# A change to a kernel

A Trainium2 kernel in Tile. Each change is traced through the code before it is run; then its result is given, and at the end why.

## The inputs

From the reference program:

~~~python
D_MODEL = 1024
BATCH = 1
SEQ = 2048
DEPTH = 1
DEC_BATCH = 1
DEC_SEQ = 32
PAST_LEN = 256
CHUNK = 64
N_PREV_CHUNKS = 8
BAND_CHUNKS = N_PREV_CHUNKS + 1
MIX_WIDTH = D_MODEL
A_WIDTH = MIX_WIDTH // 2
A_HEAD_DIM = 64
A_HEADS = A_WIDTH // A_HEAD_DIM
MAX_REL = 128
N_REL = 2 * MAX_REL + 1
B_WIDTH = MIX_WIDTH - A_WIDTH
B_HEAD_DIM = 64
B_HEADS = B_WIDTH // (2 * B_HEAD_DIM)
B_V_DIM = 2 * B_HEAD_DIM
ROPE_THETA = 500000.0
ROPE_DIM = B_HEAD_DIM // 4
EPS = 1e-6
Q_BLOCK = 128
IN_COLS = 4 * A_WIDTH + 4 * B_WIDTH
IN_SPLITS = tuple(int(v) for v in np.cumsum([A_WIDTH] * 4 + [B_WIDTH] * 4)[:-1])
kernel_name = "hybrid_chunkband_diffattn_stream_step"
_drawn_inputs = setup_inputs
def setup_inputs(seed: int = 0) -> dict:
    key = jax.random.key(seed)
    ks = jax.random.split(key, 17)
    a_keep = min(N_PREV_CHUNKS * CHUNK, PAST_LEN)
    nrm = lambda k, shape, sc: jax.random.normal(k, shape, jnp.float32) * sc
    return {
        'x_prompt': nrm(ks[0], (BATCH, SEQ, D_MODEL), 1.0),
        'x_sample': nrm(ks[1], (DEC_BATCH, DEC_SEQ, D_MODEL), 1.0),
        'cache_a_k': nrm(ks[2], (DEPTH, DEC_BATCH, a_keep, A_HEADS, A_HEAD_DIM), 1.0),
        'cache_a_v': nrm(ks[3], (DEPTH, DEC_BATCH, a_keep, A_HEADS, A_HEAD_DIM), 1.0),
        'cache_b_k': nrm(ks[4], (DEPTH, DEC_BATCH, PAST_LEN, B_HEADS, 2, B_HEAD_DIM), 1.0),
        'cache_b_v': nrm(ks[5], (DEPTH, DEC_BATCH, PAST_LEN, B_HEADS, B_V_DIM), 1.0),
        'norm_gain': 1.0 + nrm(ks[6], (DEPTH, D_MODEL), 0.05),
        'w_in': nrm(ks[7], (DEPTH, D_MODEL, IN_COLS), D_MODEL ** -0.5),
        'w_out': nrm(ks[8], (DEPTH, MIX_WIDTH, D_MODEL), MIX_WIDTH ** -0.5),
        'rel_bias': nrm(ks[9], (DEPTH, A_HEADS, N_REL), 0.1),
        'lambda_q1': nrm(ks[10], (DEPTH, B_HEAD_DIM), 0.1),
        'lambda_k1': nrm(ks[11], (DEPTH, B_HEAD_DIM), 0.1),
        'lambda_q2': nrm(ks[12], (DEPTH, B_HEAD_DIM), 0.1),
        'lambda_k2': nrm(ks[13], (DEPTH, B_HEAD_DIM), 0.1),
        'subln_gain': 1.0 + nrm(ks[14], (DEPTH, B_V_DIM), 0.05),
        'final_gain': 1.0 + nrm(ks[15], (D_MODEL,), 0.05),
    }
def setup_inputs(seed=0):
    import zlib
    import numpy as np
    out = dict(_drawn_inputs(seed))
    spreads = {}
    factors = {'rel_bias': 21.615, 'lambda_q1': 8.0, 'subln_gain': 3.574, 'lambda_q2': 3.622}
    for name, (base, spread) in spreads.items():
        noise = np.random.default_rng([zlib.crc32(name.encode()), seed]).standard_normal(out[name].shape)
        drawn = base * np.exp(spread * noise) if base else spread * noise
        out[name] = __import__('jax').numpy.asarray(drawn.astype(out[name].dtype))
    for name, factor in factors.items():
        out[name] = (out[name] * factor).astype(out[name].dtype)
    return out
~~~

## The kernel

This version passes the check below.

~~~python
from contextlib import ExitStack
import concourse.bass as bass
import concourse.tile as tile
from concourse import mybir
from concourse.masks import make_identity
from concourse._compat import with_exitstack
F32 = mybir.dt.float32
F32R = mybir.dt.float32r
AF = mybir.ActivationFunctionType
ALU = mybir.AluOpType
AX = mybir.AxisListType
P = 128
D = 1024
SEQ = 2048
NS = 32
PAST = 256
KT = D // P
NT = SEQ // P
NCH = NT // 2
EPS = 1e-6
LAMBDA_INIT = 0.2
NEG = -1.0e30
BAND = 640
SK = PAST + NS
@with_exitstack
def hybrid_step(
    ctx: ExitStack,
    tc: tile.TileContext,
    x_p: bass.AP,
    x_s: bass.AP,
    cak: bass.AP,
    cav: bass.AP,
    cbk: bass.AP,
    cbv: bass.AP,
    norm_gain: bass.AP,
    w_in: bass.AP,
    w_out: bass.AP,
    bias_p: bass.AP,
    bias_s: bass.AP,
    lams: bass.AP,
    subln: bass.AP,
    final_gain: bass.AP,
    rope_c: bass.AP,
    rope_s: bass.AP,
    y_p: bass.AP,
    y_s: bass.AP,
    akp: bass.AP,
    avp: bass.AP,
    bkp: bass.AP,
    bvp: bass.AP,
    aks: bass.AP,
    avs: bass.AP,
    bks: bass.AP,
    bvs: bass.AP,
):
    nc = tc.nc
    PE, DVE, ACT, POOL, SP = nc.tensor, nc.vector, nc.scalar, nc.gpsimd, nc.sync
    x_pv = x_p.rearrange("b s d -> (b s) d")
    x_sv = x_s.rearrange("b s d -> (b s) d")
    y_pv = y_p.rearrange("b s d -> (b s) d")
    y_sv = y_s.rearrange("b s d -> (b s) d")
    cakv = cak.rearrange("l b s h e -> (l b s) (h e)")
    cavv = cav.rearrange("l b s h e -> (l b s) (h e)")
    cbkv = cbk.rearrange("l b s h m e -> (l b s) (h m e)")
    cbvv = cbv.rearrange("l b s h e -> (l b s) (h e)")
    akpv = akp.rearrange("l b s h e -> (l b s) (h e)")
    avpv = avp.rearrange("l b s h e -> (l b s) (h e)")
    bkpv = bkp.rearrange("l b s h m e -> (l b s) (h m e)")
    bvpv = bvp.rearrange("l b s h e -> (l b s) (h e)")
    aksv = aks.rearrange("l b s h e -> (l b s) (h e)")
    avsv = avs.rearrange("l b s h e -> (l b s) (h e)")
    bksv = bks.rearrange("l b s h m e -> (l b s) (h m e)")
    bvsv = bvs.rearrange("l b s h e -> (l b s) (h e)")
    const = ctx.enter_context(tc.tile_pool(name="const", bufs=1))
    pool = ctx.enter_context(tc.tile_pool(name="work", bufs=2))
    psum = ctx.enter_context(tc.tile_pool(name="ps", bufs=1, space=bass.MemoryType.PSUM))
    dram = ctx.enter_context(tc.tile_pool(name="scratch", bufs=1, space=bass.MemoryType.DRAM))
    def e_tile(name):
        return pool.tile([P, 512], F32, name=name, tag="e", bufs=13)
    def big_tile(name):
        return pool.tile([P, 1024], F32, name=name, tag="big", bufs=3)
    def st_tile(name, n, bufs=4):
        return pool.tile([P, n], F32, name=name, tag=name, bufs=bufs)
    def s_psum():
        return psum.tile([P, 2, 512], F32, name="s_ps", tag="s", bufs=2)
    def t_psum():
        return psum.tile([P, 512], F32, name="t_ps", tag="t", bufs=2)
    def o_psum():
        return psum.tile([P, 512], F32, name="o_ps", tag="o", bufs=1)
    def z_psum():
        return psum.tile([P, 512], F32, name="z_ps", tag="z", bufs=1)
    ACT.preload_act_table_set("natural_log_exp_and_others")
    ident = const.tile([P, P], F32, name="ident")
    make_identity(nc, ident)
    onesd = const.tile([P, P], F32, name="onesd")
    DVE.memset(onesd, 1.0 / P)
    eps_t = const.tile([P, 1], F32, name="eps_t")
    DVE.memset(eps_t, EPS)
    one_t = const.tile([P, 1], F32, name="one_t")
    DVE.memset(one_t, 1.0)
    ropec = const.tile([P, NT + 1, 16], F32, name="ropec")
    ropes = const.tile([P, NT + 1, 16], F32, name="ropes")
    gcol = const.tile([P, 1], F32, name="gcol")
    nlam = const.tile([P, 1], F32, name="nlam")
    bsm = const.tile([NS, 2, SK], F32, name="bsm")
    hTs = const.tile([P, KT, 2 * NS], F32R, name="hTs")
    oTs = const.tile([P, KT, 2 * NS], F32R, name="oTs")
    qh = [const.tile([P, 2, 256], F32R, name=f"qh{i}") for i in range(2)]
    ql = [const.tile([P, 2, 256], F32R, name=f"ql{i}") for i in range(2)]
    for t in ql:
        POOL.memset(t[64:128, 0, :].bitcast(F32), 0.0)
        POOL.memset(t[0:64, 1, :].bitcast(F32), 0.0)
    p3h = [const.tile([P, 5, P], F32R, name=f"p3h{i}") for i in range(2)]
    p3l = [const.tile([P, 5, P], F32R, name=f"p3l{i}") for i in range(2)]
    for t in p3h + p3l:
        POOL.memset(t[:, 0, :].bitcast(F32), 0.0)
        POOL.memset(t[:, 4, :].bitcast(F32), 0.0)
    qzs = const.tile([P, 2, NS], F32, name="qzs")
    POOL.memset(qzs, 0.0)
    hT_d = [dram.tile([P, 2, KT, P], F32R, name=f"hTd{t}", tag=f"hTd{t}") for t in range(NT)]
    oT_d = [dram.tile([P, 2, KT, P], F32R, name=f"oTd{t}", tag=f"oTd{t}") for t in range(NT)]
    def small_loads():
        SP.dma_start(out=ropec, in_=rope_c)
        SP.dma_start(out=ropes, in_=rope_s)
        SP.dma_start(out=gcol, in_=subln)
        DVE.tensor_scalar(gcol, gcol, 1.0 - LAMBDA_INIT, 0.0, ALU.mult, ALU.add)
        lt = e_tile("lt")
        lv = lt[:, 0:256].rearrange("p (a e) -> p a e", a=4)
        SP.dma_start(out=lt[:, 0:256], in_=lams.broadcast_to([P, 256]))
        lp = lt[:, 256:384].rearrange("p (a e) -> p a e", a=2)
        DVE.tensor_tensor(lp, lv[:, 0:4:2, :], lv[:, 1:4:2, :], ALU.mult)
        ls = st_tile("ls", 2, 1)
        DVE.tensor_reduce(ls, lp, AX.X, ALU.add)
        le = st_tile("le", 2, 1)
        ACT.activation(le, ls, AF.Exp)
        DVE.scalar_tensor_tensor(nlam, le[:, 1:2], LAMBDA_INIT, le[:, 0:1], ALU.subtract, ALU.subtract)
        SP.dma_start(out=aksv[0:PAST - NS, :], in_=cakv[NS:PAST, :])
        SP.dma_start(out=avsv[0:PAST - NS, :], in_=cavv[NS:PAST, :])
    def load_w(wsrc, tags=("whi", "wlo")):
        his, los = [], []
        for k in range(KT):
            raw = pool.tile([P, 512], F32, name="wraw", tag="wraw", bufs=2)
            SP.dma_start(out=raw, in_=wsrc[k])
            hi = pool.tile([P, 512], F32R, name="whi", tag=tags[0], bufs=9)
            lo = pool.tile([P, 512], F32R, name="wlo", tag=tags[1], bufs=9)
            POOL.tensor_scalar(hi, raw, 1.0, 0.0, ALU.mult, ALU.add)
            POOL.tensor_tensor(lo, raw, hi.bitcast(F32), ALU.subtract)
            his.append(hi)
            los.append(lo)
        return his, los
    def rstd_of(ss, n, rows=P, newton=True):
        v = st_tile("rv", 1)
        DVE.tensor_scalar(v[0:rows], ss[0:rows], 1.0 / n, EPS, ALU.mult, ALU.add)
        ln = st_tile("rln", 1)
        ACT.activation(ln[0:rows], v[0:rows], AF.Ln)
        r = st_tile("rr", 1)
        ACT.activation(r[0:rows], ln[0:rows], AF.Exp, scale=-0.5)
        q = st_tile("rq", 1)
        DVE.scalar_tensor_tensor(q[0:rows], r[0:rows], r[0:rows, 0:1], v[0:rows], ALU.mult, ALU.mult)
        DVE.tensor_scalar(q[0:rows], q[0:rows], -0.5, 1.5, ALU.mult, ALU.add)
        r2 = st_tile("rr2", 1)
        DVE.tensor_tensor(r2[0:rows], r[0:rows], q[0:rows], ALU.mult)
        return r2
    def norm_rows(src, rows, gain_t, junk):
        xt = big_tile("xt")
        SP.dma_start(out=xt[0:rows], in_=src)
        ss = st_tile("ss0", 1)
        ACT.activation(junk[0:rows], xt[0:rows], AF.Square, accum_out=ss[0:rows])
        r = rstd_of(ss, D, rows)
        DVE.scalar_tensor_tensor(xt[0:rows], xt[0:rows], r[0:rows, 0:1], gain_t[0:rows], ALU.mult, ALU.mult)
        return xt
    def ht_tile():
        return pool.tile([P, 2, KT, P], F32R, name="hT", tag="hT", bufs=3)
    def make_hT(t, gain_t):
        hT = ht_tile()
        h = norm_rows(x_pv[t * P:(t + 1) * P, :], P, gain_t, hT[:, 1].rearrange("p k t -> p (k t)"))
        for g in range(2):
            tp = t_psum()
            for j in range(4):
                k = 4 * g + j
                PE.transpose(out=tp[:, j * P:(j + 1) * P], in_=h[:, k * P:(k + 1) * P], identity=ident)
            tv = tp.rearrange("p (k t) -> p k t", k=4)
            ACT.copy(out=hT[:, 0, 4 * g:4 * g + 4, :], in_=tv)
            DVE.tensor_tensor(hT[:, 1, 4 * g:4 * g + 4, :], tv, hT[:, 0, 4 * g:4 * g + 4, :].bitcast(F32), ALU.subtract)
        SP.dma_start(out=hT_d[t].bitcast(F32), in_=hT.bitcast(F32))
        return hT
    def make_hTs(gain_t):
        h = norm_rows(x_sv, NS, gain_t, ht_tile()[:, 1].rearrange("p k t -> p (k t)"))
        tp = t_psum()
        for k in range(KT):
            PE.transpose(out=tp[:, k * NS:(k + 1) * NS], in_=h[0:NS, k * P:(k + 1) * P], identity=ident[0:NS, 0:NS])
        tv = tp[:, 0:KT * NS].rearrange("p (k t) -> p k t", k=KT)
        ACT.copy(out=hTs[:, :, 0:NS], in_=tv)
        DVE.tensor_tensor(hTs[:, :, NS:2 * NS], tv, hTs[:, :, 0:NS].bitcast(F32), ALU.subtract)
    def load_T(src):
        hT = ht_tile()
        SP.dma_start(out=hT[:, 0].bitcast(F32), in_=src[:, 0].bitcast(F32))
        SP.dma_start(out=hT[:, 1].bitcast(F32), in_=src[:, 1].bitcast(F32))
        return hT
    def project(hT, W, zp):
        his, los = W
        for k in range(KT):
            PE.matmul(zp, hT[:, 0, k, :], his[k], start=(k == 0), stop=False)
            PE.matmul(zp, hT[:, 0, k, :], los[k], start=False, stop=False)
            PE.matmul(zp, hT[:, 1, k, :], his[k], start=False, stop=(k == KT - 1))
    def project_s(T, W, zp):
        his, los = W
        for k in range(KT):
            PE.matmul(zp[0:2 * NS], T[:, k, :], his[k], start=(k == 0), stop=False)
            PE.matmul(zp[0:2 * NS], T[:, k, :], los[k], start=False, stop=(k == KT - 1))
    def rope(zv, ct, st, rows, n):
        ta = pool.tile([P, 2, 4, 16], F32, name="ropet", tag="ropet", bufs=2)
        tb = pool.tile([P, 2, 4, 16], F32, name="ropeu", tag="ropeu", bufs=2)
        tav, tbv = ta[0:rows, 0:n], tb[0:rows, 0:n]
        sh = [rows, n, 4, 16]
        DVE.tensor_tensor(tav, zv[:, :, :, 0:16], ct.unsqueeze(2).broadcast_to(sh), ALU.mult)
        sh = [rows, n, 4, 8]
        DVE.tensor_tensor(tbv[:, :, :, 0:8], zv[:, :, :, 8:16], st[:, :, 0:8].unsqueeze(2).broadcast_to(sh), ALU.mult)
        DVE.tensor_tensor(tbv[:, :, :, 8:16], zv[:, :, :, 0:8], st[:, :, 8:16].unsqueeze(2).broadcast_to(sh), ALU.mult)
        DVE.tensor_tensor(zv[:, :, :, 0:16], tav, tbv, ALU.add)
    def silu(g, rows, n):
        gt_full = pool.tile([P, 2, P], F32, name="gate", tag="gate", bufs=2)
        ga_full = pool.tile([P, 2, P], F32, name="gabs", tag="gabs", bufs=1)
        gt, ga = gt_full[0:rows, 0:n], ga_full[0:rows, 0:n]
        ACT.activation(ga, g, AF.Abs)
        ACT.activation(ga, ga, AF.Exp, scale=-1.0)
        ACT.activation(ga, ga, AF.Ln, bias=one_t[0:rows])
        DVE.scalar_tensor_tensor(ga, g, 0.0, ga, ALU.min, ALU.subtract)
        ACT.activation(ga, ga, AF.Exp)
        POOL.tensor_tensor(gt, g, ga, ALU.mult)
        return gt_full
    parity = [0]
    def chunk_qkv(u, isB, c, hTs2, W):
        z = pool.tile([P, 2, 512], F32, name="z", tag="z", bufs=2)
        for tt in range(2):
            zp = z_psum()
            project(hTs2[tt], W, zp)
            ACT.copy(out=z[:, tt, :], in_=zp)
        i = u % 4
        if isB:
            zr = z[:, :, 0:256].rearrange("p t (g e) -> p t g e", g=4)
            rope(zr, ropec[:, 2 * c:2 * c + 2, :], ropes[:, 2 * c:2 * c + 2, :], P, 2)
        for tt in range(2):
            t = 2 * c + tt
            if isB:
                SP.dma_start(out=bkpv[t * P:(t + 1) * P, i * P:(i + 1) * P], in_=z[:, tt, 128:256])
                SP.dma_start(out=bvpv[t * P:(t + 1) * P, i * P:(i + 1) * P], in_=z[:, tt, 256:384])
            elif t >= 12:
                r0 = (t - 12) * P
                SP.dma_start(out=akpv[r0:r0 + P, i * P:(i + 1) * P], in_=z[:, tt, 128:256])
                SP.dma_start(out=avpv[r0:r0 + P, i * P:(i + 1) * P], in_=z[:, tt, 256:384])
        tp = t_psum()
        for tt in range(2):
            PE.transpose(out=tp[:, tt * P:(tt + 1) * P], in_=z[:, tt, 128:256], identity=ident)
            PE.transpose(out=tp[:, 256 + tt * P:256 + (tt + 1) * P], in_=z[:, tt, 0:128], identity=ident)
        ks = pool.tile([P, 2, 256], F32R, name="ks", tag="ks", bufs=9)
        tk, tq = tp[:, 0:256], tp[:, 256:512]
        par = parity[0]
        parity[0] ^= 1
        QH, QL = qh[par], ql[par]
        lo_, hi_ = slice(0, 64), slice(64, 128)
        ACT.copy(out=ks[lo_, 0, :], in_=tk[lo_])
        ACT.copy(out=ks[hi_, 1, :], in_=tk[hi_])
        DVE.tensor_tensor(ks[hi_, 0, :], tk[lo_], ks[lo_, 0, :].bitcast(F32), ALU.subtract)
        DVE.tensor_tensor(ks[lo_, 1, :], tk[hi_], ks[hi_, 1, :].bitcast(F32), ALU.subtract)
        ACT.activation(QH[lo_, 0, :], tq[lo_], AF.Copy, scale=0.125)
        ACT.activation(QH[hi_, 0, :], tq[lo_], AF.Copy, scale=0.125)
        ACT.activation(QH[lo_, 1, :], tq[hi_], AF.Copy, scale=0.125)
        ACT.activation(QH[hi_, 1, :], tq[hi_], AF.Copy, scale=0.125)
        DVE.scalar_tensor_tensor(QL[lo_, 0, :], tq[lo_], 0.125, QH[lo_, 0, :].bitcast(F32), ALU.mult, ALU.subtract)
        DVE.scalar_tensor_tensor(QL[hi_, 1, :], tq[hi_], 0.125, QH[hi_, 1, :].bitcast(F32), ALU.mult, ALU.subtract)
        vt = pool.tile([P, 2, 2, P], F32R, name="vt", tag="vt", bufs=9)
        zv = z[:, :, 256:384]
        if isB:
            vh, vl = vt[:, :, 0, :], vt[:, :, 1, :]
            POOL.tensor_scalar(vh, zv, 1.0, 0.0, ALU.mult, ALU.add)
            DVE.tensor_tensor(vl, zv, vh.bitcast(F32), ALU.subtract)
        else:
            for m in range(2):
                src = zv[:, :, 64 * m:64 * m + 64]
                vh = vt[:, :, m, 64 * m:64 * m + 64]
                vl = vt[:, :, m, 64 - 64 * m:128 - 64 * m]
                POOL.tensor_scalar(vh, src, 1.0, 0.0, ALU.mult, ALU.add)
                DVE.tensor_tensor(vl, src, vh.bitcast(F32), ALU.subtract)
        gate = silu(z[:, :, 384:512], P, 2)
        return ks, vt, QH, QL, gate
    def qk(sp_ap, QH, QL, ks, m, tt):
        qs = slice(tt * P, (tt + 1) * P)
        PE.matmul(sp_ap, QH[:, m, qs], ks[:, m, :], start=True, stop=False)
        PE.matmul(sp_ap, QL[:, m, qs], ks[:, m, :], start=False, stop=True)
    p3n = [0]
    def split_p(blocks, kind):
        tp = t_psum()
        for i, b in enumerate(blocks):
            PE.transpose(out=tp[:, i * P:(i + 1) * P], in_=b, identity=ident)
        if kind == "full":
            ph = pool.tile([P, 512], F32R, name="ph", tag="ph", bufs=2)
            pl = pool.tile([P, 512], F32R, name="pl", tag="pl", bufs=2)
            ACT.copy(out=ph, in_=tp)
            DVE.tensor_tensor(pl, tp, ph.bitcast(F32), ALU.subtract)
            return [(t[:, 0:256], t[:, 256:512]) for t in (ph, pl)]
        j = p3n[0]
        p3n[0] ^= 1
        ph, pl = p3h[j], p3l[j]
        tv = tp[:, 0:384].rearrange("p (b t) -> p b t", b=3)
        ACT.copy(out=ph[:, 1:4, :], in_=tv)
        DVE.tensor_tensor(pl[:, 1:4, :], tv, ph[:, 1:4, :].bitcast(F32), ALU.subtract)
        if kind == "diag":
            return [(t[:, 1:3, :], t[:, 0:4:3, :]) for t in (ph, pl)]
        return [(t[:, 1:5:3, :], t[:, 2:4, :]) for t in (ph, pl)]
    def finish_o(u, c, gate, o_src, isB):
        gp = t_psum()
        for tt in range(2):
            PE.transpose(out=gp[:, tt * P:(tt + 1) * P], in_=gate[:, tt, :], identity=ident)
        og = pool.tile([P, 256], F32, name="og", tag="og", bufs=2)
        DVE.tensor_tensor(og, o_src, gp[:, 0:256], ALU.mult)
        oT = pool.tile([P, 2, 256], F32R, name="oT", tag="oT", bufs=2)
        ACT.copy(out=oT[:, 0, :], in_=og)
        POOL.tensor_tensor(oT[:, 1, :], og, oT[:, 0, :].bitcast(F32), ALU.subtract)
        for tt in range(2):
            SP.dma_start(out=oT_d[2 * c + tt][:, :, u, :].bitcast(F32), in_=oT[:, :, tt * P:(tt + 1) * P].bitcast(F32))
    def subnorm(ob, n):
        sq = pool.tile([P, 256], F32, name="sq", tag="sq", bufs=1)
        op, vp = ob[:, 0:n], ob[:, 256:256 + n]
        ACT.activation(sq[:, 0:n], op, AF.Square)
        PE.matmul(vp, onesd, sq[:, 0:n], start=True, stop=True)
        rs = pool.tile([P, 256], F32, name="rs", tag="rs", bufs=1)
        ACT.activation(rs[:, 0:n], vp, AF.Ln, bias=eps_t)
        ACT.activation(rs[:, 0:n], rs[:, 0:n], AF.Exp, scale=-0.5)
        on = pool.tile([P, 256], F32, name="on", tag="on", bufs=1)
        DVE.scalar_tensor_tensor(on[:, 0:n], op, gcol[:, 0:1], rs[:, 0:n], ALU.mult, ALU.mult)
        return on
    def softmax_diff(nb, nmx, sm, rows=P):
        a = st_tile("da", 8, 3)
        av = a.rearrange("p (m b) -> p m b", m=2)[0:rows, :, 0:nb]
        r = st_tile("dr", 2)
        if nb == 1:
            DVE.reciprocal(av, sm)
            DVE.tensor_scalar(av[:, 1], av[:, 1], nlam[0:rows, 0:1], 0.0, ALU.mult, ALU.add)
            return av
        nm = st_tile("dn", 2)
        DVE.tensor_reduce(nm[0:rows], nmx, AX.X, ALU.min)
        f = st_tile("df", 8)
        fv = f.rearrange("p (m b) -> p m b", m=2)[0:rows, :, 0:nb]
        DVE.tensor_tensor(fv, nm[0:rows].unsqueeze(2).broadcast_to([rows, 2, nb]), nmx, ALU.subtract)
        ACT.activation(fv, fv, AF.Exp)
        fs = st_tile("dfs", 8)
        fsv = fs.rearrange("p (m b) -> p m b", m=2)[0:rows, :, 0:nb]
        DVE.tensor_tensor(fsv, fv, sm, ALU.mult)
        DVE.tensor_reduce(r[0:rows], fsv, AX.X, ALU.add)
        DVE.reciprocal(r[0:rows], r[0:rows])
        DVE.tensor_scalar(r[0:rows, 1:2], r[0:rows, 1:2], nlam[0:rows, 0:1], 0.0, ALU.mult, ALU.add)
        DVE.tensor_tensor(av, fv, r[0:rows].unsqueeze(2).broadcast_to([rows, 2, nb]), ALU.mult)
        return av
    def attn_b(u, c, kss, vts, QH, QL, gate):
        attn = []
        vts = list(vts)
        for tt in range(2):
            t = 2 * c + tt
            nk = (t + 1) * P
            nb = (nk + 511) // 512
            nmx = st_tile("nmx", 8, 3).rearrange("p (m b) -> p m b", m=2)
            sm = st_tile("sm", 8, 3).rearrange("p (m b) -> p m b", m=2)
            es = []
            for b in range(nb):
                w = min(512, nk - b * 512)
                sp = s_psum()
                for m in range(2):
                    for j in range((w + 255) // 256):
                        qk(sp[:, m, j * 256:(j + 1) * 256], QH, QL, kss[2 * b + j], m, tt)
                if b == nb - 1:
                    DVE.memset(sp[0:64, :, w - 64:w], NEG)
                DVE.tensor_reduce(nmx[:, :, b], sp[:, :, 0:w], AX.X, ALU.max, negate=True)
                eb = []
                for m in range(2):
                    e = e_tile("e")
                    ACT.activation(e[:, 0:w], sp[:, m, 0:w], AF.Exp, bias=nmx[:, m, b:b + 1], accum_out=sm[:, m, b:b + 1])
                    eb.append(e)
                es.append((eb, w))
            av = softmax_diff(nb, nmx[:, :, 0:nb], sm[:, :, 0:nb])
            row = []
            for b, (eb, w) in enumerate(es):
                POOL.tensor_scalar(eb[0][:, 0:w], eb[0][:, 0:w], av[:, 0, b:b + 1], 0.0, ALU.mult, ALU.add)
                DVE.scalar_tensor_tensor(eb[1][:, 0:w], eb[1][:, 0:w], av[:, 1, b:b + 1], eb[0][:, 0:w], ALU.mult, ALU.add)
                row.append(eb[1])
            attn.append(row)
        yield
        def blk(tt, kt):
            return attn[tt][kt // 4][:, (kt % 4) * P:(kt % 4 + 1) * P]
        op = o_psum()
        for kp in range(c + 1):
            k0, k1 = 2 * kp, 2 * kp + 1
            if kp < c:
                pts = split_p([blk(0, k0), blk(1, k0), blk(0, k1), blk(1, k1)], "full")
            else:
                pts = split_p([blk(0, k0), blk(1, k0), blk(1, k1)], "diag")
            for kk in range(2):
                first, last = (kp == 0 and kk == 0), (kp == c and kk == 1)
                vh, vl = vts[kp][:, kk, 0, :], vts[kp][:, kk, 1, :]
                PE.matmul(op[:, 0:256], vh, pts[0][kk], start=first, stop=False)
                PE.matmul(op[:, 0:256], vl, pts[0][kk], start=False, stop=False)
                PE.matmul(op[:, 0:256], vh, pts[1][kk], start=False, stop=last)
        on = subnorm(op, 256)
        finish_o(u, c, gate, on, True)
    def attn_a(u, c, kss, vts, QH, QL, gate, bias):
        c0 = max(0, c - 2)
        vts = list(vts)
        rows = {}
        for m in range(2):
            for tt in range(2):
                t = 2 * c + tt
                k0 = max(0, t - 4)
                w = (t - k0 + 1) * P
                s0 = (k0 - 2 * c0) * P
                b0 = (k0 - t + 4) * P
                sp = s_psum().rearrange("p a b -> p (a b)")
                for cc in range(c0, c + 1):
                    o = (cc - c0) * 256
                    qk(sp[:, o:o + 256], QH, QL, kss[cc], m, tt)
                nmx = st_tile("nma", 1, 6)
                e = big_tile("ea")
                ev = e[:, 0:w]
                mx = st_tile("mxa", 1, 6)
                DVE.tensor_tensor_reduce(ev, sp[:, s0:s0 + w], bias[:, m, b0:b0 + w], 1.0, NEG, ALU.add, ALU.max, mx)
                DVE.tensor_scalar(nmx, mx, -1.0, 0.0, ALU.mult, ALU.add)
                sm = st_tile("sma", 1, 6)
                ACT.activation(ev, ev, AF.Exp, bias=nmx, accum_out=sm)
                DVE.reciprocal(sm, sm)
                POOL.tensor_scalar(ev, ev, sm[:, 0:1], 0.0, ALU.mult, ALU.add)
                rows[m, tt] = (e, k0)
        yield
        op = o_psum()
        for m in range(2):
            def blk(tt, kt):
                e, k0 = rows[m, tt]
                return e[:, (kt - k0) * P:(kt - k0 + 1) * P]
            oc = slice(m * 256, (m + 1) * 256)
            for cc in range(c0, c + 1):
                k0, k1 = 2 * cc, 2 * cc + 1
                if cc == c:
                    pts = split_p([blk(0, k0), blk(1, k0), blk(1, k1)], "diag")
                elif cc == c - 2:
                    pts = split_p([blk(0, k0), blk(0, k1), blk(1, k1)], "first")
                else:
                    pts = split_p([blk(0, k0), blk(1, k0), blk(0, k1), blk(1, k1)], "full")
                for kk in range(2):
                    first, last = (cc == c0 and kk == 0), (cc == c and kk == 1)
                    v = vts[cc][:, kk, m, :]
                    PE.matmul(op[:, oc], v, pts[0][kk], start=first, stop=False)
                    PE.matmul(op[:, oc], v, pts[1][kk], start=False, stop=last)
        ot = pool.tile([P, 256], F32, name="on", tag="on", bufs=1)
        lo_, hi_ = slice(0, 64), slice(64, 128)
        ACT.copy(out=ot[lo_], in_=op[hi_, 0:256])
        ACT.copy(out=ot[hi_], in_=op[lo_, 256:512])
        DVE.tensor_tensor(ot[lo_], op[lo_, 0:256], ot[lo_], ALU.add)
        DVE.tensor_tensor(ot[hi_], op[hi_, 256:512], ot[hi_], ALU.add)
        finish_o(u, c, gate, ot, False)
    def sample_unit(u, isB, W):
        i = u % 4
        cols = slice(i * P, (i + 1) * P)
        ck, cv = (cbkv, cbvv) if isB else (cakv, cavv)
        kv = e_tile("kvs").rearrange("p (a t e) -> p a t e", a=2, t=2)
        SP.dma_start(out=kv[:, 0], in_=ck[:, cols].rearrange("(t p) e -> p t e", p=P))
        SP.dma_start(out=kv[:, 1], in_=cv[:, cols].rearrange("(t p) e -> p t e", p=P))
        if not isB:
            SP.dma_start(out=bsm, in_=bias_s[:, 2 * i:2 * i + 2, :])
        zp = z_psum()
        project_s(hTs, W, zp)
        zs = e_tile("zs")
        ACT.copy(out=zs[0:NS], in_=zp[NS:2 * NS])
        DVE.tensor_tensor(zs[0:NS], zp[0:NS], zs[0:NS], ALU.add)
        if isB:
            rope(zs[0:NS, 0:256].rearrange("p (t g e) -> p t g e", t=1, g=4), ropec[0:NS, NT:NT + 1, :], ropes[0:NS, NT:NT + 1, :], NS, 1)
            SP.dma_start(out=bksv[:, cols], in_=zs[0:NS, 128:256])
            SP.dma_start(out=bvsv[:, cols], in_=zs[0:NS, 256:384])
        else:
            SP.dma_start(out=aksv[PAST - NS:PAST, cols], in_=zs[0:NS, 128:256])
            SP.dma_start(out=avsv[PAST - NS:PAST, cols], in_=zs[0:NS, 256:384])
        gate = silu(zs[0:NS, 384:512].rearrange("p (t e) -> p t e", t=1), NS, 1)
        yield
        tp = t_psum()
        for j in range(2):
            PE.transpose(out=tp[:, j * P:(j + 1) * P], in_=kv[:, 0, j, :], identity=ident)
        PE.transpose(out=tp[:, 256:288], in_=zs[0:NS, 128:256], identity=ident[0:NS, 0:NS])
        PE.transpose(out=tp[:, 288:320], in_=zs[0:NS, 0:128], identity=ident[0:NS, 0:NS])
        PE.transpose(out=tp[:, 320:352], in_=gate[0:NS, 0, :], identity=ident[0:NS, 0:NS])
        kT = e_tile("kTs")
        ACT.copy(out=kT[:, 0:SK], in_=tp[:, 0:SK])
        ACT.copy(out=kT[:, SK:SK + NS], in_=tp[:, 320:352])
        ACT.activation(qzs[0:64, 0, :], tp[0:64, 288:320], AF.Copy, scale=0.125)
        ACT.activation(qzs[64:128, 1, :], tp[64:128, 288:320], AF.Copy, scale=0.125)
        sp = s_psum()
        for m in range(2):
            PE.matmul(sp[0:NS, m, 0:SK], qzs[:, m, :], kT[:, 0:SK], start=True, stop=True)
        nmx = st_tile("nmx", 8, 3).rearrange("p (m b) -> p m b", m=2)
        sm = st_tile("sm", 8, 3).rearrange("p (m b) -> p m b", m=2)
        es = []
        for m in range(2):
            e = e_tile("es")
            ev = e[0:NS, 0:SK]
            src = sp[0:NS, m, 0:SK]
            if not isB:
                DVE.tensor_tensor(ev, src, bsm[:, m, :], ALU.add)
                src = ev
            DVE.tensor_reduce(nmx[0:NS, m, 0:1], src, AX.X, ALU.max, negate=True)
            ACT.activation(ev, src, AF.Exp, bias=nmx[0:NS, m, 0:1], accum_out=sm[0:NS, m, 0:1])
            es.append(ev)
        smv = sm[0:NS, :, 0:1]
        op = o_psum()
        if isB:
            av = softmax_diff(1, nmx[0:NS, :, 0:1], smv, NS)
            POOL.tensor_scalar(es[0], es[0], av[:, 0, 0:1], 0.0, ALU.mult, ALU.add)
            DVE.scalar_tensor_tensor(es[1], es[1], av[:, 1, 0:1], es[0], ALU.mult, ALU.add)
            ps = [es[1]]
        else:
            DVE.reciprocal(smv, smv)
            for m in range(2):
                POOL.tensor_scalar(es[m], es[m], sm[0:NS, m, 0:1], 0.0, ALU.mult, ALU.add)
            ps = es
        tp2 = t_psum()
        for m, e in enumerate(ps):
            for j in range(3):
                w = min(P, SK - j * P)
                PE.transpose(out=tp2[0:w, (3 * m + j) * NS:(3 * m + j + 1) * NS], in_=e[:, j * P:j * P + w], identity=ident[0:NS, 0:NS])
        pT = e_tile("pTs")
        npb = 3 * len(ps)
        for m in range(len(ps)):
            ACT.copy(out=pT[:, 3 * m * NS:(3 * m + 2) * NS], in_=tp2[:, 3 * m * NS:(3 * m + 2) * NS])
            ACT.copy(out=pT[0:NS, (3 * m + 2) * NS:(3 * m + 3) * NS], in_=tp2[0:NS, (3 * m + 2) * NS:(3 * m + 3) * NS])
        for m in range(len(ps)):
            for j in range(3):
                rhs = pT[:, (3 * m + j) * NS:(3 * m + j + 1) * NS]
                oc = slice(m * NS, (m + 1) * NS)
                if j < 2:
                    PE.matmul(op[:, oc], kv[:, 1, j, :], rhs, start=(j == 0), stop=False)
                else:
                    PE.matmul(op[:, oc], zs[0:NS, 256:384], rhs[0:NS], start=False, stop=True)
        og = pool.tile([P, 256], F32, name="og", tag="og", bufs=2)
        gT = kT[:, SK:SK + NS]
        if isB:
            on = subnorm(op, NS)
            DVE.tensor_tensor(og[:, 0:NS], on[:, 0:NS], gT, ALU.mult)
        else:
            DVE.tensor_tensor(og[0:64, 0:NS], op[0:64, 0:NS], gT[0:64], ALU.mult)
            DVE.tensor_tensor(og[64:128, 0:NS], op[64:128, NS:2 * NS], gT[64:128], ALU.mult)
        ACT.copy(out=oTs[:, u, 0:NS], in_=og[:, 0:NS])
        DVE.tensor_tensor(oTs[:, u, NS:2 * NS], og[:, 0:NS], oTs[:, u, 0:NS].bitcast(F32), ALU.subtract)
    small_loads()
    gain_t = big_tile("gain_t")
    SP.dma_start(out=gain_t, in_=norm_gain.broadcast_to([P, D]))
    order = [4, 0, 5, 1, 6, 2, 7, 3]
    pend = None
    pend_s = None
    steps = [(n, c) for n in range(len(order)) for c in range(NCH)]
    def get_hT(i):
        if i >= len(steps):
            return None
        n, c = steps[i]
        if n == 0:
            return [make_hT(2 * c + tt, gain_t) for tt in range(2)]
        return [load_T(hT_d[2 * c + tt]) for tt in range(2)]
    Ws = {0: load_w(w_in[order[0] // 4, order[0] % 4])}
    hTn = get_hT(0)
    for i, (n, c) in enumerate(steps):
        u = order[n]
        isB = u >= 4
        W = Ws[n]
        if c == 0:
            kss, vts = [], []
            bias = None
            if not isB:
                bias = pool.tile([P, 2, BAND], F32, name="bias", tag="bias", bufs=1)
                SP.dma_start(out=bias, in_=bias_p[:, 2 * u:2 * u + 2, :])
                POOL.memset(bias[0:64, :, BAND - 64:BAND], NEG)
                POOL.memset(bias[64:128, :, 0:64], NEG)
        ks, vt, QH, QL, gate = chunk_qkv(u, isB, c, hTn, W)
        kss.append(ks)
        vts.append(vt)
        hTn = get_hT(i + 1)
        if n == 0 and c == NCH - 1:
            make_hTs(gain_t)
        for _ in pend or ():
            pass
        for _ in pend_s or ():
            pass
        pend_s = None
        pend = attn_b(u, c, kss, vts, QH, QL, gate) if isB else attn_a(u, c, kss, vts, QH, QL, gate, bias)
        next(pend)
        if not isB and c >= 2:
            kss[c - 2] = vts[c - 2] = None
        if c == NCH - 1:
            pend_s = sample_unit(u, isB, W)
            next(pend_s)
            if n + 1 < len(order):
                v = order[n + 1]
                Ws[n + 1] = load_w(w_in[v // 4, v % 4])
    W0 = load_w(w_out[0])
    W1 = load_w(w_out[1], ("ks", "vt"))
    for _ in pend:
        pass
    for _ in pend_s:
        pass
    fg = big_tile("fg")
    SP.dma_start(out=fg, in_=final_gain.broadcast_to([P, D]))
    for t in range(NT + 1):
        rows = P if t < NT else NS
        yt = [e_tile("y0"), e_tile("y1")]
        oT = load_T(oT_d[t]) if t < NT else None
        ss = st_tile("ss", 2)
        for half, W in enumerate((W0, W1)):
            cs = slice(half * 512, (half + 1) * 512)
            y = yt[half][0:rows]
            SP.dma_start(out=y, in_=x_pv[t * P:(t + 1) * P, cs] if t < NT else x_sv[:, cs])
            zp = z_psum() if half else o_psum()
            if t < NT:
                project(oT, W, zp)
            else:
                project_s(oTs, W, zp)
                ys = e_tile("ys")
                ACT.copy(out=ys[0:NS], in_=zp[NS:2 * NS])
                DVE.tensor_tensor(y, y, ys[0:NS], ALU.add)
            DVE.tensor_tensor(y, zp[0:rows], y, ALU.add)
            sq = e_tile("sqf")
            ACT.activation(sq[0:rows], y, AF.Square, accum_out=ss[0:rows, half:half + 1])
        s1 = st_tile("ss1", 1)
        DVE.tensor_tensor(s1[0:rows], ss[0:rows, 0:1], ss[0:rows, 1:2], ALU.add)
        r = rstd_of(s1, D, rows)
        dst = y_pv[t * P:(t + 1) * P, :] if t < NT else y_sv
        for half in range(2):
            cs = slice(half * 512, (half + 1) * 512)
            y = yt[half][0:rows]
            DVE.scalar_tensor_tensor(y, y, r[0:rows, 0:1], fg[0:rows, cs], ALU.mult, ALU.mult)
            SP.dma_start(out=dst[:, cs], in_=y)
_INS = ['x_prompt', 'x_sample', 'cache_a_k', 'cache_a_v', 'cache_b_k', 'cache_b_v', 'norm_gain', 'w_in', 'w_out',
        'bias_p', 'bias_s', 'lams', 'subln', 'final_gain', 'rope_c', 'rope_s']
_OUTS = [((1, 2048, 1024), 'float32'), ((1, 32, 1024), 'float32'),
         ((1, 1, 512, 8, 64), 'float32'), ((1, 1, 512, 8, 64), 'float32'),
         ((1, 1, 2048, 4, 2, 64), 'float32'), ((1, 1, 2048, 4, 128), 'float32'),
         ((1, 1, 256, 8, 64), 'float32'), ((1, 1, 256, 8, 64), 'float32'),
         ((1, 1, 32, 4, 2, 64), 'float32'), ((1, 1, 32, 4, 128), 'float32')]
def _layout(inputs):
    import numpy as np
    a = {k: np.asarray(v) for k, v in inputs.items()}
    w = a['w_in'][0].reshape(KT, P, 2, 4, 4, P)
    r = {k: a[k] for k in ('x_prompt', 'x_sample', 'cache_a_k', 'cache_a_v', 'cache_b_k', 'cache_b_v', 'norm_gain')}
    r['w_in'] = w.transpose(2, 4, 0, 1, 3, 5).reshape(2, 4, KT, P, 512)
    r['w_out'] = a['w_out'][0].reshape(KT, P, 2, 512).transpose(2, 0, 1, 3)
    rb = a['rel_bias'][0]
    idx = np.clip(np.arange(P)[:, None] + 512 - np.arange(BAND)[None, :], -128, 128) + 128
    r['bias_p'] = rb[:, idx].transpose(1, 0, 2)
    idx = np.clip(PAST + np.arange(NS)[:, None] - np.arange(SK)[None, :], -128, 128) + 128
    r['bias_s'] = rb[:, idx].transpose(1, 0, 2)
    r['lams'] = np.concatenate([a['lambda_q1'], a['lambda_k1'], a['lambda_q2'], a['lambda_k2']], axis=1)
    r['subln'] = a['subln_gain'].reshape(P, 1)
    r['final_gain'] = a['final_gain'].reshape(1, D)
    inv = (500000.0 ** (-np.arange(0, 16, 2) / 16)).astype(np.float32)
    pos = np.zeros((NT + 1, P), np.float32)
    pos[:NT] = np.arange(SEQ).reshape(NT, P)
    pos[NT, :NS] = PAST + np.arange(NS)
    ang = (pos[:, :, None] * inv).astype(np.float64)
    c, s = np.cos(ang).astype(np.float32), np.sin(ang).astype(np.float32)
    r['rope_c'] = np.concatenate([c, c], axis=2).transpose(1, 0, 2)
    r['rope_s'] = np.concatenate([-s, s], axis=2).transpose(1, 0, 2)
    return r
def kernel(**inputs):
    import numpy as _np
    import concourse.bacc as _bacc
    import concourse.tile as _tile
    from concourse import mybir as _mybir
    from concourse.bass_utils import run_bass_kernel_spmd as _run
    laid = _layout(inputs)
    nc = _bacc.Bacc("TRN2", target_bir_lowering=False, num_devices=1)
    arrays, args = {}, []
    for name in _INS:
        a = _np.ascontiguousarray(laid[name])
        arrays[f"in_{name}_dram"] = a
        args.append(nc.dram_tensor(f"in_{name}_dram", a.shape, _mybir.dt.from_np(a.dtype), kind="ExternalInput").ap())
    for i, (shape, dtype) in enumerate(_OUTS):
        dt = _mybir.dt.from_np(_np.dtype(dtype))
        args.append(nc.dram_tensor(f"out_{i}_dram", shape, dt, kind="ExternalOutput").ap())
    with _tile.TileContext(nc) as tc:
        hybrid_step(tc, *args)
    r = _run(nc, [arrays], core_ids=[0])
    return tuple(r.results[0][f"out_{i}_dram"] for i in range(len(_OUTS)))
~~~

## The check

Each version is built for the chip and then run in the instruction-level simulator with its race detector on. The run must end, and the outputs must be finite and agree with the reference within bounds. A version can fail by a data race, a semaphore race, a deadlock, NaN or inf, wrong values, a read of memory that it has not written, or a refusal by the build. The simulator fills memory that was never written with NaN and refuses most reads of bytes that still belong to an earlier tile. Tile gives a tile its slot at its first write; tiles of one tag take their slots in the order in which the code first writes them, while other ready work may be reordered; a deadlock over slots is found when the kernel is built.

## Change 1, to the kernel above

~~~diff
--- before.py
+++ after.py
@@ -144,7 +144,7 @@
             hi = pool.tile([P, 512], F32R, name="whi", tag=tags[0], bufs=9)
             lo = pool.tile([P, 512], F32R, name="wlo", tag=tags[1], bufs=9)
             POOL.tensor_scalar(hi, raw, 1.0, 0.0, ALU.mult, ALU.add)
-            POOL.tensor_tensor(lo, raw, hi.bitcast(F32), ALU.subtract)
+            DVE.tensor_tensor(lo, raw, hi.bitcast(F32), ALU.subtract)
             his.append(hi)
             los.append(lo)
         return his, los
@@ -577,23 +577,23 @@
         kss.append(ks)
         vts.append(vt)
         hTn = get_hT(i + 1)
-        if n == 0 and c == NCH - 1:
+        if n == 0 and c == NCH - 3:
             make_hTs(gain_t)
+        if c == NCH - 1 and n + 1 < len(order):
+            v = order[n + 1]
+            Ws[n + 1] = load_w(w_in[v // 4, v % 4])
         for _ in pend or ():
             pass
-        for _ in pend_s or ():
-            pass
-        pend_s = None
+        if c == 0:
+            for _ in pend_s or ():
+                pass
         pend = attn_b(u, c, kss, vts, QH, QL, gate) if isB else attn_a(u, c, kss, vts, QH, QL, gate, bias)
         next(pend)
         if not isB and c >= 2:
             kss[c - 2] = vts[c - 2] = None
-        if c == NCH - 1:
+        if c == NCH - 2:
             pend_s = sample_unit(u, isB, W)
             next(pend_s)
-            if n + 1 < len(order):
-                v = order[n + 1]
-                Ws[n + 1] = load_w(w_in[v // 4, v % 4])
     W0 = load_w(w_out[0])
     W1 = load_w(w_out[1], ("ks", "vt"))
     for _ in pend:
~~~

### Trace

1. The diff, in order.
- `load_w`: the `lo` subtraction moves from POOL to DVE (tags `wraw`, `whi`, `wlo`).
- `make_hTs` moves from n=0, c=7 to n=0, c=5 (`hTs`, one `hT` junk tile, one `big` tile, one `t` PSUM tile).
- The next unit's `load_w` moves ahead of the drain of `pend` at c=7.
- `pend_s` is drained only at c=0, and `pend_s = None` goes.
- `sample_unit` is created and advanced to its yield at c=6 instead of c=7 (tags `e`, `gate`, `z`, and `bsm`).

2. `DVE.tensor_tensor(lo, raw, hi.bitcast(F32), ALU.subtract)`: is it legal on the Vector engine? All three are SBUF tiles [128, 512] starting at partition 0, so the two inputs share a start quadrant. `hi` is written by POOL just before and read under the same tile, so Tile supplies the wait. `wraw` has two buffers, and its last reader is now on DVE, which its release follows. Closed.

3. Does `hTs` exist before its first reader? `make_hTs(gain_t)` at c=5 writes both halves `hTs[:, :, 0:NS]` and `[NS:2*NS]`. The first reader is `project_s(hTs, W, zp)` at c=6. The `hT` tag has three slots. The two tiles for c=5 have been projected, the two for c=6 are made, and the junk tile takes a slot that the c=5 projections free. It ends with its Square, before the tiles for c=7 need it. `gain_t` remains in use until `get_hT` at c=6 makes the tiles for c=7. Closed by code order.

4. Does the early `load_w` overwrite weights still needed? `whi` and `wlo` have nine slots and eight tiles each per load. The last readers of the old `W` are `project_s` at c=6, inside the part before the yield, and `chunk_qkv` at c=7. Both are written before the new load, so the seven reused slots wait only for those matmuls. The last unit has `n + 1 == len(order)` and loads nothing here. `W0` and `W1` follow the loop as before. Closed.

5. Is an exhausted or empty generator mishandled? At n=0, c=0, `pend_s or ()` gives the empty tuple. At c=6 a generator is stored and stopped at its yield; at c=0 of the next n it runs out. For the last n it is finished after the loop by `for _ in pend_s`. Each is finished exactly once, and `oTs[:, u]` is complete before `project_s(oTs, W, zp)`. Closed.

6. `gate` has two slots. At c=6 gate(6) and the sample's gate hold both, and gate(7) needs one. `finish_o(u, c, gate, ...)` for c=6 transposes gate(6) without needing gate(7), so reordering can free it. At the next c=0 the new gate likewise waits on `finish_o` for c=7. This tag does not itself close a cycle. `bsm` is written for an A unit only after the previous sample unit was drained at c=0. Closed.

7. Tag `e` has thirteen slots. Which tiles live across the new interval? `sample_unit` writes `kvs` and `zs` before its yield. The readers after it are the transposes of `kv[:, 0, j, :]` and `zs`, then the final matmuls on `kv[:, 1, j, :]` and `zs[0:NS, 256:384]`. So both tiles are held from c=6 until the second half, which is now written after all of c=7's `attn_b` first half.

8. Run `attn_b` by hand at n=0 (u=4, a B unit).
- c=0: tt=0 has nk=128, nb=1, two `e` tiles; no sample is pending.
- c=3: t=6 gives nk=896 and t=7 gives nk=1024, nb=2 each, so the peak is 2+4=6.
- c=6: nb=4 for both rows, peak 4+8=12; the sample unit starts only afterwards.
- c=7: `pend` for c=6 is drained first, freeing its rows. `kvs` and `zs` hold 2.
- c=7, tt=0: t=14, nk=1920, nb=4 writes eight, total 10. After `softmax_diff` the four `eb[0]` tiles are freed and four `eb[1]` stay: total 6.
- c=7, tt=1: nk=2048, nb=4 writes eight more. None can be freed until `softmax_diff` has `sm` for all four blocks and both m. The demand is 6+8=14 against 13.
In the old order the sample unit began after this peak, so the same stretch needed 12.

9. Who can free a slot for the eighth tile (b=3, m=1)? `kvs` and `zs` need the sample's second half, whose `kTs`, `es` and `pTs` are also of tag `e` and are first written later in code. Tag order puts them behind the blocked tile. Without `pT`, the last matmuls on `kv` and `zs` cannot run. That exit is shut.

10. The other candidates are the four tt=0 rows. Can part 2 of `attn_b` run far enough ahead? Block 0 of tt=0 is read by `blk(0, 0)` to `blk(0, 3)`, in the `split_p` calls for kp=0 and kp=1. Each call interleaves `blk(0, k0), blk(1, k0), blk(0, k1), blk(1, k1)` in one `t` tile, one PSUM bank. Row 1 needs the tt=1 softmax, which needs the blocked tile. `blk(0, 1)` stands behind `blk(1, 0)` among TensorE writes to that bank, which Tile keeps in queue order. If that order binds here, `blk(0, 1)` never issues and row 0's first tile is not released. The only escape would have the scheduler pull two of the four tt=0 transposes, `blk(0, 1)` and `blk(0, 3)`, past their row-1 neighbours, using both `t` slots. The printed lines do not give that order.

11. A units do not meet this peak: `attn_a` takes its rows from tag `big`, so the held pair stays within thirteen. The B case is already met in the first unit.

12. Weighing: weights, `hTs` and generator handling close. The `e` tag demands fourteen live tiles of thirteen at n=0, c=7, with the waiting tile, the row-1 softmax and the releases depending on one another. The forecast is a deadlock over slots found when the kernel is built. Doubt remains over the transposes being reordered.

Verdict before the run: it deadlocks (chance of passing: 22 in 100).

### Result

The version deadlocked.

~~~text
DeadlockException: Deadlock detected!
Tile bias_7245 (needed by I-7246, InstDMACopy from kernel.py::573) is waiting for a slot of tag 'bias' (without tag= or offset=, a tile's tag is its name) of pool 'work' (bufs=1); all of that tag's slots are held by bias_2916.
Tile whi_4711 (needed by I-4713, InstTensorScalarPtr from kernel.py::146) is waiting for a slot of tag 'whi' (without tag= or offset=, a tile's tag is its name) of pool 'work' (bufs=9); all of that tag's slots are held by whi_2589, whi_2595, whi_2601, whi_2607, whi_2613, whi_2619, whi_2625, whi_2631, whi_4705.
Tile wraw_4721 (needed by I-4722, InstDMACopy from kernel.py::143) is waiting for a slot of tag 'wraw' (without tag= or offset=, a tile's tag is its name) of pool 'work' (bufs=2); all of that tag's slots are held by wraw_4709, wraw_4715.
Tile e_2893 (needed by I-2894, InstActivation from kernel.py::377) is waiting for a slot of tag 'e' (without tag= or offset=, a tile's tag is its name) of pool 'work' (bufs=13); all of that tag's slots are held by e_2770, e_2784, e_2798, e_2813, e_2848, e_2850, e_2862, e_2864, e_2876, e_2878, e_2891, kvs_2452, zs_2472.
Tile gate_2994 (needed by I-3001, InstTensorTensor from kernel.py::230) is waiting for a slot of tag 'gate' (without tag= or offset=, a tile's tag is its name) of pool 'work' (bufs=2); all of that tag's slots are held by gate_2483, gate_2573.
Tile t_ps_3039 (needed by I-3040, InstMatmult from kernel.py::295) is waiting for a slot of tag 't' of pool 'ps' (bufs=2); all of that tag's slots are held by t_ps_3009, t_ps_3024.
Tile vt_3312 (needed by I-3313, InstTensorScalarPtr from kernel.py::283) is waiting for a slot of tag 'vt' (without tag= or offset=, a tile's tag is its name) of pool 'work' (bufs=9); all of that tag's slots are held by vt_1057, vt_1368, vt_1718, vt_2119, vt_2570, vt_2989, vt_346, vt_538, vt_769.
[cut]
~~~

## Trying a fix

Step 8 found it: e_2893 is the eighth tt=1 tile, and the thirteen holders are four row-0 tiles, e_2848 to e_2891 (seven), kvs_2452 and zs_2472. The sample must finish before `attn_b` at c=7 opens; draining there also needs no added buffer.

~~~diff
--- before.py
+++ after.py
@@ -585,5 +585,5 @@
         for _ in pend or ():
             pass
-        if c == 0:
+        if c == NCH - 1:
             for _ in pend_s or ():
                 pass
~~~

At c=7 the rows of c=6 are drained first, then the sample finishes with six `e` tiles: `kvs`, `zs`, `kTs`, two `es`, `pTs`. `attn_b` then peaks at 4+8=12 of 13. `gate` for c=7 still waits only on `finish_o` for c=6, and no tile is added, so space is unchanged. The final loop over the exhausted generator does nothing. The risk left is a second fault in the early weight loads or the A units' three `big` slots, hidden so far. Chance of passing: 86 in 100.

The patched version passed the check.

The run confirms that draining the sample unit ahead of `attn_b` at c=7 ends the deadlock; the patched version was not run on a chip. The patch cures the fault and keeps the early start, but gives up holding the sample's second half back until the next c=0. "The sample must finish" is too strong: tiles kept outside tag `e` would also lower the peak. No hunk was tested alone.

## Why change 1 failed

The deciding rule is Tile's: tiles of one tag are first written in code order, and a slot is reused only after the last use of its tile. A tile carried over a `yield` therefore counts in the peak of whatever is written before the generator resumes. If its last use itself waits for further tiles of that tag, it cannot leave. The kernel before the change wrote `kvs` and `zs` only after `next(pend)` at c=7, past the unit's largest demand.

On a chip. The build stops while the instructions are being ordered, so no program exists and nothing reaches a chip.

The trace in hindsight. Steps 8 and 9 decided it, and the listed holders bear out their count. Step 10 left one doubt as "If that order binds here", a guess at the scheduler's reach. The result settles it: the tt=0 tiles were not released, and t_ps_3009 and t_ps_3024 hold both `t` slots, likely the first two `split_p` tiles of c=7, begun but not completed; had both taken their two tt=0 blocks, the first tile of row 0 would have been released. `gate` is also listed as waiting, behind gate_2483 and gate_2573, whose readers stand behind the `e` stall. The patched version passed with the early weight loads and the early start of `sample_unit` in place, which agrees with steps 3 and 4.

To carry over. When a change starts a generator earlier or finishes it later, so that its tiles stay held across another routine, add those held tiles to that routine's peak under the same tag, and check whether the code that frees them needs further tiles of that tag.
